# A change to a kernel

A Trainium2 kernel in raw Bass. Each change is traced through the code before it is run; then its result is given, and at the end why.

## The inputs

From the reference program:

~~~python
D_MODEL = 2048
BATCH = 1
SEQ = 256
DEPTH = 1
HEAD_DIM = 128
N_HEADS_A = 8
N_HEADS_B = 8
D_A = N_HEADS_A * HEAD_DIM
D_B = N_HEADS_B * HEAD_DIM
D_MIX = D_A + D_B
IDX_HEADS = 16
IDX_DIM = 64
DSA_TOPK_MAX = 256
MOBA_BLOCK = 256
MOBA_TOPK_MAX = 3
DSA_Q_CHUNK = 64
MOBA_Q_CHUNK = 16
RMS_EPS = 1e-6
NEG_INF = -1e30
COL_WIDTHS = [D_A, D_A, D_A, D_A,
              IDX_HEADS * IDX_DIM, IDX_DIM, IDX_HEADS,
              D_B, D_B, D_B, D_B]
D_IN = sum(COL_WIDTHS)
COL_SPLITS = [int(s) for s in np.cumsum(COL_WIDTHS)[:-1]]
D_MIX_2 = D_MODEL
RWKV_HEAD = 64
RWKV_WIDTH = D_MIX_2 // 2
RWKV_HEADS = RWKV_WIDTH // RWKV_HEAD
DECAY_LORA = 64
AAA_LORA = 64
GATE_LORA = 160
GN_EPS = 64e-5
QK_NOPE = 128
QK_ROPE = 64
V_HEAD = 128
MLA_WIDTH = D_MIX_2 - RWKV_WIDTH
MLA_HEADS = MLA_WIDTH // V_HEAD
Q_LORA = 512
KV_LORA = 512
ROPE_THETA = 10000.0
Q_BLOCK = 128
D_FF = 5632
CONV_W = 3
NORM_EPS = 1e-6
NEG_INF_2 = -1e30
D_IN_2 = sum(IN_SPLITS)
def setup_inputs(seed=0):
    out = dict(first_inputs(seed))
    for name, value in second_inputs(seed + 1).items():
        if name != "x":
            out[name + "_2"] = value
    return out
def setup_inputs(seed=0):
    import zlib
    import numpy as np
    out = dict(_drawn_inputs(seed))
    spreads = {}
    factors = {'b_ada': 5.589,
     'g_norm': 4.218,
     'q_norm_a': 8.0,
     'k_norm_a': 8.0,
     'k_norm_idx': 5.782,
     'q_norm_b': 8.0,
     'k_norm_b': 8.0,
     'rwkv_w2_2': 64.0,
     'rwkv_k_k_2': 27.481,
     'rwkv_gn_w_2': 16.184,
     'rwkv_gn_b_2': 45.61,
     'mla_q_norm_g_2': 8.0,
     'mla_kv_norm_g_2': 5.574,
     'ffn_conv_b_2': 27.61,
     'rwkv_k_a_2': 5.085,
     'rwkv_r_k_2': 3.729,
     'ffn_norm_g_2': 7.636}
    for name, (base, spread) in spreads.items():
        noise = np.random.default_rng([zlib.crc32(name.encode()), seed]).standard_normal(out[name].shape)
        drawn = base * np.exp(spread * noise) if base else spread * noise
        out[name] = jnp.asarray(drawn.astype(out[name].dtype))
    for name, factor in factors.items():
        out[name] = (out[name] * factor).astype(out[name].dtype)
    return out
~~~

## The kernel

This version passes the check below. Parts that the changes do not touch are left out, as marked.

~~~python
from contextlib import ExitStack
import numpy as np
import concourse.bass as bass
from concourse import mybir
F32 = mybir.dt.float32
F32R = mybir.dt.float32r
I32 = mybir.dt.int32
ALU = mybir.AluOpType
ACT = mybir.ActivationFunctionType
AX_X = mybir.AxisListType.X
ds = bass.ds
P = 128
L = 256
TT = L // P
D = 2048
KT = D // P
# ... lines 17 to 20 left out
IDX_COL = 4 * D_A
KW_COL = IDX_COL + IDX_HEADS * IDX_DIM
# ... lines 23 to 27 left out
NSLOT = 4
PK = 4
PIECES = KT // PK
CH = 512
# ... lines 32 to 92 left out
def build(nc, a, out):
    ctx = ExitStack()
    with ctx:
# ... lines 96 to 99 left out
        BANK = [ctx.enter_context(nc.psum_tensor(f"bank{i}", [P, 512], F32)) for i in range(8)]
# ... lines 101 to 105 left out
        WR = sb("WR", 4096, NSLOT, PK * CH)
        WL = sb("WL", 4096, NSLOT, PK * CH, dt=F32R)
        WH = sb("WH", 12288, 2, PK * CH, dt=F32R)
        HX = sb("HX", 16384, 2, KT, L, dt=F32R)
        HH, HL = HX[:, 0], HX[:, 1]
# ... lines 111 to 123 left out
        used = [0]
        def at(off, *shape):
# ... lines 126 to 128 left out
            used[0] = off + n
# ... lines 130 to 176 left out
        CA = at(4608, KT, 32)
        ada_w = [at(8192 + PK * CH * i, PK * CH) for i in range(4)]
        gate_sum = at(19200, CH)
        xT = at(0, KT, L)
        c_rows = at(16896, P)
        gate_row = at(22016, D)
        CW = at(24224, KT, 32)
# ... lines 184 to 215 left out
        HX2 = sb("HX2", 27088 + 13744, 2, KT, L, dt=F32R)
# ... lines 217 to 260 left out
        AH = sb("AH", 16384, 2, PK, L, dt=F32R)
        AL = sb("AL", 18432, 2, PK, L, dt=F32R)
# ... lines 263 to 265 left out
        HX3 = sb("HX3", 27088 + 11312, 2, KT, L, dt=F32R)
# ... lines 267 to 272 left out
        piece_done = sem("piece_done")
        lo_ready_dve = sem("lo_ready_dve")
        half_done = sem("half_done")
# ... lines 276 to 300 left out
        hi_ready, lo_ready, ht_ready, a_ready, c_wide = map(
            sem, ["hi_ready", "lo_ready", "ht_ready", "a_ready", "c_wide"])
# ... lines 303 to 428 left out
        n_wo = n_gate + KT
# ... lines 430 to 454 left out
        def tiles_of(n):
            return PK
        def nth(n):
            return n - sum(whole(m) for m in range(n))
        n_end = n_dn + 4 * (FT // PK)
# ... lines 460 to 465 left out
        def lows_before(n):
            split = [m for m in range(n) if not whole(m)]
            both = sum(shared(m) for m in split)
            return 2 * len(split) - both, both
        def low_part(eng, n, s, more, ready):
            w = (s, width_of(n), tiles_of(n))
            eng.wait_ge(hi_ready, more * 2 + (2 * nth(n) + s + 1))
            eng.tensor_tensor(half(WL, n % NSLOT, *w), half(WR, n % NSLOT, *w), half(WH, nth(n) % 2, *w),
# ... lines 474 to 490 left out
        def view(tensor, at_slot, width, k=PK):
            return tensor[:, at_slot, :].rearrange("p (k n) -> p k n", k=k)[:, :, 0:width]
        def half(tensor, at_slot, s, width, k):
            return view(tensor, at_slot, width, k)[:, s * k // 2:(s + 1) * k // 2, :]
        @block.sync
        def _(sp):
            def load(n, src, width, k=PK, shift=0):
                if n >= NSLOT or not isinstance(shift, int):
                    sp.wait_ge(piece_done, shift + (n - NSLOT + 1))
                sp.dma_start(view(WR, n % NSLOT, width, k), src).then_inc(piece_in[n % NSLOT], 16)
            def chunk(n, w, c0, width, shift=0):
                for q in range(PIECES):
                    src = w[q * PK * P:(q + 1) * PK * P, ds(c0, width)]
                    load(n + q, src.rearrange("(k p) n -> p k n", p=P), width, shift=shift)
            w_ada, w_in, w_out = a["w_ada"][0], a["w_in"][0], a["w_out"][0]
            def ada_row(n, k, c0):
                if n >= NSLOT:
                    sp.wait_ge(piece_done, n - NSLOT + 1)
                sp.dma_start(WR[:, n % NSLOT, :], w_ada[k * P:(k + 1) * P, c0:c0 + D]).then_inc(piece_in[n % NSLOT], 16)
            w_mod = w_ada[:, 0:2 * D].rearrange("(i k p) (h c n) -> i c p k h n", k=2, p=P, h=2, c=4)
            def ada_quarter(m, first, end):
                for i in range(first, end):
# ... lines 513 to 518 left out
            def in_piece(q, i):
                c0, width = ((KW_COL, P), (0, CH), (IDX_COL, CH), (CH, CH), (IDX_COL + CH, CH))[i]
                src = w_in[q * PK * P:(q + 1) * PK * P, c0:c0 + width]
                load(n_in + IN_PIECES * q + i, src.rearrange("(k p) n -> p k n", p=P), width)
# ... lines 523 to 531 left out
            for q in range(4):
                in_piece(q, 0)
                in_piece(q, 1)
                for i, (first, end) in enumerate(((0, 3), (3, 4), (4, 6))):
                    if q < 3:
                        ada_quarter(q + 1, first, end)
# ... lines 538 to 544 left out
            for k in range(KT):
# ... lines 546 to 554 left out
            def low_rank(n, name, p0, r0, r):
                sp.wait_ge(piece_done, n - NSLOT + 1)
# ... lines 557 to 559 left out
            for n, w, width in ((n_uq, w_uq, 2 * (DH + ROPE)), (n_ukv, w_ukv, 4 * DH)):
                for j in range(4):
                    load(n + j, w[:, j * width:(j + 1) * width].rearrange("(k p) n -> p k n", p=P), width)
            low_rank(n_g2, "rwkv_g2_2", 0, 0, P)
            low_rank(n_g2 + 1, "rwkv_g2_2", 0, P, 32)
            for m, (c, q) in enumerate(WO2_ORDER):
# ... lines 566 to 569 left out
                src = a["w_out_2"][0][q * PK * P:(q + 1) * PK * P, c * CH:(c + 1) * CH]
# ... lines 571 to 575 left out
            with sp.Fori(0, FT // PK) as i:
                for c in range(4):
                    src = wd[ds(i * (PK * P), PK * P), c * CH:(c + 1) * CH]
                    load(n_dn + c, src.rearrange("(k p) n -> p k n", p=P), CH, shift=i * PIECES)
            for s in range(2):
                for t in range(TT):
                    sp.wait_ge(fin_ready, TT * s + t + 1)
                    o = slice(s * D // 2, (s + 1) * D // 2)
# ... lines 584 to 586 left out
        def _(pool):
# ... lines 588 to 609 left out
            def lows(first, end):
                with pool.Fori(0, (end - first) // PIECES) as i:
                    for q in range(PIECES):
                        low(first + q, i * PIECES)
# ... lines 614 to 632 left out
            pool.wait_ge(piece_done, n_low)
# ... lines 634 to 649 left out
            pool.wait_ge(rk_ready, 1)
            pool.wait_ge(piece_done, n_g2)
            pool.wait_ge(kk_ready, 1)
            def fold(dst, src):
                own.link(pool.tensor_tensor(dst, src[:, 0:N], src[:, N:2 * N], ALU.add))
            def half_blocks(dst, compare):
                own.link(pool.affine_select(out=block_tmp, in_=head_ones, compare_op=compare, fill=0.0, base=0,
                                            pattern=[[1, P]], channel_multiplier=-1))
                fold(dst, block_tmp)
            half_blocks(below, ALU.is_gt)
            half_blocks(upto_diag, ALU.is_ge)
            def level_mask(dst, b, odd):
                own.link(pool.memset(block_tmp, 0.0))
                v = block_tmp.rearrange("p (j two m) -> p j two m", two=2, m=b)[:, :, odd, :]
                nb, at_row = P // (2 * b), (1 - odd) * b
                own.link(pool.memset(v, 1.0))
                own.link(pool.affine_select(out=v, in_=v, compare_op=ALU.is_ge, fill=0.0, base=-at_row,
                                            pattern=[[-2 * b, nb], [0, b]], channel_multiplier=1))
                own.link(pool.affine_select(out=v, in_=v, compare_op=ALU.is_ge, fill=0.0, base=at_row + b - 1,
                                            pattern=[[2 * b, nb], [0, b]], channel_multiplier=-1))
                fold(dst, block_tmp)
            level_mask(level0, 1, 0)
            for m in range(LEVELS):
                level_mask(level[m], 1 << m, 1)
            pool.memset(small[:, 508:509], 0.0).then_inc(scan_masks, 1)
            P_, S_ = Steps(pe_step, pe_names), Steps(pe_state, pe_state_names)
            D_, L_ = Steps(dve_step, dve_names), Steps(pool_step, pool_names)
            def below_level(m, s, c):
                if c >= 1:
                    P_.wait(pool, f"T{m}_{s}", c - 1)
                L_.mark(pool.tensor_tensor(LM[s][m - 1], LBr[c % 2][s][:, :, 1, :],
                                           level[m].unsqueeze(1).to_broadcast([P, 4, N]), ALU.mult), f"M{m}_{s}")
            for c in range(NCH):
                for s in range(2):
                    D_.wait(pool, f"LB_{s}", c)
                    below_level(1, s, c)
                    if c >= 2:
                        S_.wait(pool, f"U_{s}", c - 2)
                    z = Zi[c % 2][s]
                    L_.mark(pool.tensor_tensor(z, LBr[c % 2][s][:, :, 1, :], level[0].unsqueeze(1).to_broadcast([P, 4, N]),
                                               ALU.mult), f"Zm_{s}")
                    L_.wait(pool, f"Zm_{s}", c)
                    L_.mark(pool.tensor_tensor(z, z, I2.unsqueeze(1).to_broadcast([P, 4, N]), ALU.add), f"Z0_{s}")
                    for m in range(2, LEVELS):
                        below_level(m, s, c)
            own.link(pool.memset(head_sel, 0.0))
            for g in range(4):
                v = head_sel.rearrange("p (h m) -> p h m", h=2)
                own.link(pool.affine_select(out=v, in_=v, compare_op=ALU.not_equal, fill=1.0, base=-32 * g,
                                            pattern=[[-16, 2], [0, N]], channel_multiplier=1))
            pool.memset(small[:, 509:510], 0.0).then_inc(sel_set, 1)
            for g in range(4):
                k = slice(8 + 2 * g, 10 + 2 * g)
                pool.wait_ge(y_hi, g + 1)
                pool.tensor_tensor(HL[:, k, :], YMT[:, 2 * g:2 * g + 2, :], HH[:, k, :], ALU.subtract).then_inc(ht_ready, 1)
                if g == 1:
                    low(n_wo2)
            for m in range(1, PIECES):
                low(n_wo2 + m)
            lows(n_wo2 + PIECES, n_dn)
            lows(n_dn, n_end)
# ... lines 711 to 716 stand in the diff
                    pe.wait_ge(lo_ready_dve, more + (by_dve + 1))
                elif k % (pk // 2) == 0:
                    pe.wait_ge(lo_ready, more * (1 if shared(n) else 2) + (by_pool + k // (pk // 2) + 1))
            def done(k, last, pk=PK):
                if k == pk // 2 - 1:
                    last.then_inc(half_done, 1)
                elif k == pk - 1:
                    last.then_inc(piece_done, 1)
            def arrived(n):
                pe.wait_ge(piece_in[n % NSLOT], 16 * (n // NSLOT + 1))
            def product(out, stat, mov, start, stop):
# ... lines 728 to 745 stand in the diff
                    for k in range(pk):
                        kk = q * pk + k
                        begin(kk)
                        split(n + q, k, more, pk)
                        for f in range(width // P):
                            o = slice(f * P, (f + 1) * P)
                            last = product(BANK[2 * pair + f // 2][:, (f % 2) * L:(f % 2 + 1) * L],
                                           (wh[:, k, o], wl[:, k, o]), (HH[:, kk, :], HL[:, kk, :]),
                                           kk == 0 and f % 2 == 0, kk == KT - 1)
                        done(k, last, pk)
# ... lines 756 to 775 stand in the diff
                    o = slice(32 * g, 32 * g + 32)
                    last = pe.matmul(bank[o, :], CW[:, k, :], WR[:, n % NSLOT, g * CH:(g + 1) * CH], start=k == 0,
                                     stop=k == KT - 1)
                last.then_inc(piece_done, 1)
            def mod_piece(n):
                i = n % 8
                pe.wait_ge(ada_in[n % 4], 32 * (n // 4 + 1))
                if i == 0 and n >= 8:
                    pe.wait_ge(mod_ready, n // 8)
                for g in range(4):
                    o = slice(32 * g, 32 * g + 32)
                    last = pe.matmul(BANK[0][o, :], CA[:, 2 * i + g // 2, :], ada_w[n % 4][:, g * CH:(g + 1) * CH],
                                     start=i == 0, stop=i == 7)
                last.then_inc(ada_done, 1)
            def mod_cols(m):
                pe.wait_ge(row_took, m + 1)
                for j in range(4):
                    last = pe.matmul(BANK[0][:, 2 * j:2 * j + 2], mod_row[:, j * P:(j + 1) * P], half_col,
                                     start=True, stop=True)
                last.then_inc(mod_cols_ready, 1)
            def piece(n, q, token, first, width):
                if token:
                    i = (n - n_in) % IN_PIECES
                    if q == 3 and i == 3:
                        pe.wait_ge(act_took, 4)
                    elif q or i == 3:
                        pe.wait_ge(qsum_took, 4 * q + (2 if i == 3 else 0))
                wh, wl = view(WH, nth(n) % 2, width), view(WL, n % NSLOT, width)
                for k in range(PK):
                    kk = q * PK + k
                    if kk % 2 == 0:
                        pe.wait_ge(ht_ready, kk // 2 + 1)
                    split(n, k)
                    if token:
                        for t in range(TT):
                            o = slice(t * P, (t + 1) * P)
                            last = product(BANK[first + t][:, 0:width], (HH[:, kk, o], HL[:, kk, o]),
                                           (wh[:, k, :], wl[:, k, :]), k == 0, k == PK - 1)
                    else:
                        for f in range(width // P):
                            o = slice(f * P, (f + 1) * P)
                            last = product(BANK[first + f // 2][:, (f % 2) * L:(f % 2 + 1) * L],
                                           (wh[:, k, o], wl[:, k, o]), (HH[:, kk, :], HL[:, kk, :]),
                                           kk == 0 and f % 2 == 0, kk == KT - 1)
                    done(k, last)
            def to_feature(src, g, first, base, scaled=False):
                bank = BANK[first + (base + g) % 2]
                if base + g >= 2:
                    pe.wait_ge(xT_taken, 2 * (base + g - 1))
                for f in range(2):
                    for t in range(TT):
                        o = bank[:, f * L + t * P:f * L + (t + 1) * P]
                        x = src[:, t, (2 * g + f) * P:(2 * g + f + 1) * P]
                        last = (pe.matmul(o, x, diag[:, t, :], start=True, stop=True) if scaled else
                                pe.transpose(o, x, ident[:]))
                last.then_inc(xT_ready, 1)
            def all_to_feature(src, kt, first, base):
                for g in range(kt // 2):
                    to_feature(src, g, first, base)
            def taken(ht, *turn):
                def begin(kk):
                    if kk % 2 == 0:
                        if turn and kk // 2 + 2 < 8:
                            turn[0](kk // 2 + 2)
                        pe.wait_ge(ht_ready, ht + kk // 2 + 1)
                return begin
            pe.wait_ge(consts_set, 1)
            pe.wait_ge(c_in, 16)
            pe.transpose(BANK[7][:, 0:KT], c_rows[0:KT, :], ident[0:KT, 0:KT]).then_inc(cT_ready, 1)
# ... lines 845 to 865 left out
            for q in range(4):
                more = 8 * (q + 1)
                mod_cols(q)
                for i, (token, first, width) in enumerate(((False, 1, P), (True, 2, CH), (False, 4, CH), (True, 2, CH), (False, 6, CH))):
# ... lines 870 to 872 left out
                    piece(n_in + IN_PIECES * q + i, q, token, first, width)
# ... lines 874 to 893 left out
            def index_from(s):
                def begin(kk):
                    if kk % 2 == 1:
                        index_step(s + kk // 2)
                return begin
# ... lines 899 to 907 left out
            def first_heads(c):
                def begin(kk):
                    if kk == (6, 10)[c]:
                        if c == 0:
                            pe.wait_ge(kb_ready, 1)
                        turn_heads(0, c)
                return begin
            for b in range(2):
                for j in range(8):
# ... lines 917 to 919 left out
                    begin = lambda kk: None
                    if b == 0 and j in (2, 3):
                        begin = first_heads(j - 2)
                    elif b == 0 and j in (5, 6):
                        begin = index_from(8 * (j - 5))
                    tok_chunk(n_br + PIECES * j, j % 2, CH, more=b * (8 * PIECES), begin=begin)
# ... lines 926 to 952 left out
            def gate_chunk(g):
                o = slice(32 * g, 32 * g + 1)
# ... lines 955 to 974 left out
            def beside_out(c):
                if c == 0:
                    return y_turned
                def begin(kk):
                    if kk in (6, 10):
                        turn_x(2 * (c - 1) + (kk == 10), 16, 0)
                return begin
            for c in range(4):
                if c >= 2:
                    pe.wait_ge(x_updated, 2 * (c - 1))
                tok_chunk(n_wo + PIECES * c, c % 2, CH, begin=beside_out(c))
# ... lines 986 to 988 left out
            def last_turns(base, updated, ht):
                def begin(kk):
                    if kk in (4, 6):
                        turn_x(6 + (kk == 6), base, updated)
                    if kk % 2 == 0:
                        pe.wait_ge(ht_ready, ht + kk // 2 + 1)
                return begin
            pe.wait_ge(x_updated, 6)
            wide_chunk(n_wag, 6, 3 * P, begin=last_turns(16, 0, 16), hx=HX2)
            row_of(1, 1)
            pe.wait_ge(xT_taken, 2 * 24)
            for j in range(3):
                if j == 2:
                    pe.wait_ge(act_took, ACT_RKV + 2)
                tok_chunk(n_c + PIECES * j, (2, 1, 2)[j], C_WIDTH[j], hx=HX2)
            def rkv_chunk(i, j):
# ... lines 1005 to 1012 left out
                wide_chunk(n_rkv + PIECES * j, 4 * j, CH, more=i * (2 * PIECES), hx=HX2)
# ... lines 1014 to 1029 left out
            for g in range(4):
                if g == 2:
                    pe.wait_ge(xT_taken, 2 * 29)
                for f in range(2):
                    for q in range(2):
                        rows_ = slice(64 * q, 64 * q + 64)
# ... lines 1036 to 1040 left out
                else:
                    last.then_inc(piece_done, 2)
            pe.wait_ge(rw_small_took, 4)
            for part, (n, stride) in enumerate(((n_uq, 192), (n_uq + 2, 192), (n_ukv, 256), (n_ukv + 2, 256))):
# ... lines 1045 to 1065 left out
                width = stride - P
                for m in range(2):
                    for t in range(TT):
                        for k in range(4):
                            last = pe.matmul(BANK[2 + t][:, 2 * m * width:2 * (m + 1) * width].rearrange("p (h n) -> p h n", h=2),
# ... lines 1071 to 1073 left out
                    last.then_inc(piece_done, 1)
# ... lines 1075 to 1086 left out
            def gate_rank(g):
# ... lines 1088 to 1103 left out
                else:
                    last.then_inc(piece_done, 2)
# ... lines 1106 to 1122 left out
            halves = (slice(0, N), slice(N, P))
            chunk_of = lambda v, c: v[:, :, c * C:(c + 1) * C]
            def four(s, bank, c0, width, *terms):
                o = BANK[4 * s + bank][:, c0:c0 + 4 * width].rearrange("p (q n) -> p q n", q=4)
# ... lines 1127 to 1170 left out
                    elif m == 2:
                        AS_.wait(pe, f"P1_{s}", c)
                        D_.wait(pe, f"Z{LEVELS - 1}_{s}", c)
                        S_.mark(four(s, 2, 4 * N, N, (of_pair(Zi[par][s]), of_pair(P1[s]))), f"U_{s}")
                    elif m == 3:
                        AS_.wait(pe, f"U_{s}", c)
                        S_.mark(four(s, 2, 0, N, *([(of_pair(ST[s]), of_set(r_, s))] if c else []), (of_pair(Us[s]), lb(s, 0)),
                                     (of_pair(Vp[par][s]), ak(s, 0))), f"Y_{s}")
                if m == 3 and c < NCH - 1:
                    for s in range(2):
                        tok = lambda i: (lambda h, q: BKt[par][s][h, (4 * i + q) * N:(4 * i + q + 1) * N])
                        S_.mark(four(s, 3, 0, N, (tok(0), of_pair(Us[s])), (tok(1), of_pair(Vp[par][s]))), f"S_{s}")
            pe.wait_ge(ops_ready, 5)
            pe.wait_ge(scan_masks, 1)
            for c in range(NCH):
                par = c % 2
                products(c)
                for m in range(1, LEVELS):
                    for s in range(2):
                        L_.wait(pe, f"M{m}_{s}", c)
                        if m == 1:
                            D_.wait(pe, f"X0_{s}", c)
                        else:
                            A_.wait(pe, f"X{m - 1}_{s}", c)
                        if m == 4 and c >= 1:
                            DS_.wait(pe, f"Sum_{s}", c - 1)
                        P_.mark(four(s, 3, 0, N, (of_pair(LM[s][m - 1]), of_pair(Xi[s]))), f"T{m}_{s}")
                    if c >= 1 and m < 3:
                        state_step(m, c - 1)
                    for s in range(2):
                        D_.wait(pe, f"T{m}_{s}", c)
                        if m == 1:
                            L_.wait(pe, f"Z0_{s}", c)
                            D_.wait(pe, f"AK_{s}", c)
                        if m < LEVELS - 1:
                            P_.mark(four(s, 0, 0, N, (of_pair(Zi[par][s]), of_pair(T2[s]))), f"X{m}_{s}")
                        P_.mark(four(s, 1, 0, N, (of_pair(T2[s]), of_pair(Zi[par][s]))), f"Z{m}_{s}")
                    if c >= 1 and m == 3:
                        state_step(m, c - 1)
                    if c == NCH - 1 and m == 4:
                        state_step(1, c)
            for m in (2, 3):
                state_step(m, NCH - 1)
            for s in range(2):
                AS_.wait(pe, f"Y_{s}", NCH - 1)
            pe.wait_ge(g_copied, 4)
            for g in range(4):
                pe.matmul(BANK[g][:, :], head_ones, YR[:, 2 * g:2 * g + 2, :], start=True, stop=True) \
                    .then_inc(y_sum, 1)
            def y_squares():
                for g in range(4):
                    pe.wait_ge(y_sq, g + 1)
                    last = pe.matmul(BANK[0][32 * g:32 * g + 32, :], head_rows, YQ[:, 2 * g:2 * g + 2, :], start=True, stop=True)
                last.then_inc(y_sum, 1)
            def y_spread():
                pe.wait_ge(y_rstd_sq, 1)
                pe.wait_ge(sel_set, 1)
                for g in range(4):
                    o = slice(32 * g, 32 * g + 32)
                    pe.matmul(BANK[g][:, :], head_sel[o, :], y_scale[o, :], start=True, stop=True).then_inc(y_sum, 1)
            def out2_piece(m, begin=lambda kk: None):
# ... lines 1232 to 1246 stand in the diff
            def recurred(kk):
                if kk % 2 == 0:
                    pe.wait_ge(g_took, kk + 2)
            out2_piece(0, attended)
            y_squares()
            out2_piece(1, attended)
            y_spread()
            for m in range(2, 4):
                out2_piece(m)
            pe.wait_ge(y_normed, 2)
            for m in range(4, 6):
                out2_piece(m)
            for m in range(6, 8):
                out2_piece(m, recurred)
            for m in range(8, 4 * PIECES):
                if m == 12:
                    pe.wait_ge(x_updated, 8 + 4)
                if m in (9, 10, 11, 12, 13, 14):
                    turn_x(m - 9, 35, 8)
                out2_piece(m)
            def turns3(kk):
                last_turns(35, 8, 28)(kk)
                if kk == 12:
                    row_of(7, 2)
            def gate_up(i, begin=lambda kk: None):
                pe.wait_ge(raw_taken, i * 4 + RAW_C)
                wide_chunk(n_gu, 0, CH, more=i * (2 * PIECES), begin=begin, hx=HX3)
                if isinstance(i, int):
                    pe.wait_ge(row_ready_taken, 2)
                pe.wait_ge(up_taken, i * 4 + 1)
                wide_chunk(n_gu + PIECES, 4, CH, more=i * (2 * PIECES), hx=HX3)
            gate_up(0, begin=turns3)
            with pe.Fori(1, FF // CH) as i:
                gate_up(i)
            def down(g, first, final, more=0):
                pe.wait_ge(a_ready, more + (g + 1))
                for c in range(4):
                    if first and c % 2 == 0:
# ... lines 1285 to 1297 stand in the diff
                down(2, False, False, more=i * 2)
            down(9, False, False)
            down(10, False, True)
        @block.scalar
        def _(act):
            own = Chain(act, act_chain_s)
            act.dma_start(c_rows[0:KT, :], a["c"][0].rearrange("(a n) -> a n", n=P)).then_inc(c_in, 16)
            for t in range(TT):
                act.dma_start(X[:, t, :], a["x"][0, t * P:(t + 1) * P, :]).then_inc(x_in, 16)
            def high(n, more=0, first=lambda s: None):
                for s in range(2):
                    first(s)
                    if s == 0:
                        act.wait_ge(piece_in[n % NSLOT], more * (16 // NSLOT) + 16 * (n // NSLOT + 1))
                    if nth(n) >= 2 or not isinstance(more, int):
                        if s == 0:
                            act.wait_ge(half_done, more + (nth(n) - 1))
                        else:
                            act.wait_ge(piece_done, more + (SPLIT[nth(n) - 2] + 1))
                    w = (s, width_of(n + more if isinstance(more, int) else n), tiles_of(n))
                    act.activation(half(WH, nth(n) % 2, *w), half(WR, n % NSLOT, *w), ACT.Copy).then_inc(hi_ready, 1)
            def rest_then_next(n, more=0, following=True, rest=True):
                for q in (2, 3, 4, 5)[0 if rest else 2:4 if following else 2]:
                    high(n + q, more)
            def sqrt_of(dst, src):
                return act.activation(dst, src, ACT.Sqrt)
            def read_chunk(n, pair, dsts, func=ACT.Copy, more=0, width=CH, parts=P):
                act.wait_ge(piece_done, more + (n + PIECES))
                for t, dst in enumerate(dsts):
                    act.activation(dst, BANK[2 * pair + t][0:parts, 0:width], func).then_inc(act_took, 1)
            act.wait_ge(cT_ready, 1)
            act.activation(cs, BANK[7][:, 0:KT], ACT.Silu).then_inc(cs_ready, 1)
            act.wait_ge(rows_clear, 1)
            load_params(act, PARAMS[:18])
            act.wait_ge(x_in, 32)
            for t in range(TT):
                act.activation(XN[t], X[:, t, :], ACT.Square, accum_out=ss[:, t:t + 1]).then_inc(ssq_ready, 1)
            act.wait_ge(var_ready, 1)
            sqrt_of(rstd, rstd).then_inc(rstd_ready, 1)
            act.wait_ge(rstd_ready, 1)
            act.activation(XN[1], X[:, 1, :], ACT.Copy, scale=rstd[:, 1:2]).then_inc(xn_ready, 1)
            for g in range(8):
                act.wait_ge(xT_ready, g + 1)
                act.activation(xT[:, 2 * g:2 * g + 2, :].rearrange("p f n -> p (f n)"), BANK[4 + g % 2][:, :],
                               ACT.Copy).then_inc(xT_taken, 2)
            def take_feature(dsts, base, gains=None, first=4):
                for g in range(len(dsts) // 2):
                    act.wait_ge(xT_ready, base + g + 1)
                    for f in range(2):
                        k = 2 * g + f
                        act.activation(dsts[k], BANK[first + (base + g) % 2][:, f * L:(f + 1) * L], ACT.Copy,
                                       scale=gains[k] if gains else 1.0).then_inc(xT_taken, 1)
            def take_one(hf, g, base, ht, gains):
                act.wait_ge(xT_ready, base + g + 1)
                if g >= 2:
                    act.wait_ge(ht_ready, ht + g - 1)
                for f in range(2):
                    act.activation(hf[:, g % 2, f, :], BANK[4 + (base + g) % 2][:, f * L:(f + 1) * L], ACT.Copy,
                                   scale=gains[2 * g + f]).then_inc(xT_taken, 1)
            def take_split(hf, groups, base, ht, n, gains=None, biases=None):
                for g in range(groups):
# ... lines 1359 to 1372 left out
            for q in range(4):
# ... lines 1374 to 1382 left out
                if q == 3:
                    act.wait_ge(piece_done, n + 1)
# ... lines 1385 to 1389 left out
            def take_stage(i):
                act.wait_ge(piece_done, n_in + 3 * IN_PIECES + 2 * i + 2)
                for t in range(TT):
                    act.activation(stage[:, i, t, :], BANK[2 + t][:, :], ACT.Copy).then_inc(act_took, 1)
            def take_queries(j):
                act.wait_ge(piece_done, n_in + 3 * IN_PIECES + 2 * j + 3)
# ... lines 1396 to 1432 left out
            for b in range(2):
                more = b * (8 * PIECES)
                for j in range(8):
                    if b == 0 and j < 2:
                        continue
                    n, pair = n_br + PIECES * j, j % 2
                    scoring = b == 0 and j in (5, 6)
                    relus = lambda p: dict(first=lambda s: index_relu(8 * (j - 5) + 2 * p + s)) if scoring else {}
# ... lines 1441 to 1449 left out
                    if j < 4:
                        if j >= 2:
                            act.wait_ge(headT_ready, b * 4 + (j - 1))
                        read_chunk(n, pair, [stage[:, j % 2, t, :] for t in range(TT)], more=more)
                    elif j < 6:
                        read_chunk(n, pair, [V1[:, ds(b, 1), t, (j - 4) * CH:(j - 3) * CH].rearrange("p o n -> p (o n)")
                                             for t in range(TT)], more=more)
                    else:
                        read_chunk(n, pair, [Z1[:, ds(b, 1), t, (j - 6) * CH:(j - 5) * CH].rearrange("p o n -> p (o n)")
# ... lines 1459 to 1461 left out
            act.wait_ge(piece_done, n_gate)
            act.dma_start(gate_row, a["b_ada"][0:1, 2 * D:3 * D].to_broadcast([P, D])).then_inc(bgate_in, 16)
            def take_y(g):
                act.wait_ge(xT_ready, 8 + g + 1)
                act.activation(HH[:, 2 * g:2 * g + 2, :].rearrange("p k n -> p (k n)"), y_bank(g)[:, :],
                               ACT.Copy).then_inc(xT_taken, 2)
            def gate_then_high(h):
                if h in Y_TURNS:
                    take_y(Y_TURNS.index(h))
                if h == 2 * HEADS - 1:
                    act.wait_ge(piece_done, n_gate + KT)
# ... lines 1473 to 1490 left out
            gains2 = [col("attn_norm_g_2", k) for k in range(KT)]
# ... lines 1492 to 1512 left out
            for j in range(3):
                rest_then_next(n_c + PIECES * j)
                act.wait_ge(piece_done, n_c + PIECES * (j + 1))
# ... lines 1516 to 1535 left out
            def low_rank_out(r):
                if r % 4 < 3:
                    act.wait_ge(rw_small, r % 4 + 1)
                else:
                    act.wait_ge(piece_done, n_low + 2)
# ... lines 1541 to 1547 left out
            take_feature([KPT[:, k, :] for k in range(2)], 24, first=2)
            for q, name in enumerate(("mla_q_norm_g_2", "mla_kv_norm_g_2")):
                take_feature([CT[:, 4 * q + k, :] for k in range(4)], 25 + 2 * q, [col(name, k) for k in range(4)], first=2)
# ... lines 1551 to 1553 left out
            for part in range(4):
# ... lines 1555 to 1559 left out
                act.wait_ge(piece_done, n_uq + 2 * (part + 1))
# ... lines 1561 to 1583 left out
            def gate_out(g):
# ... lines 1585 to 1588 left out
                else:
                    act.wait_ge(piece_done, n_wo2)
# ... lines 1591 to 1628 left out
            for g in range(4):
                act.activation(HH[:, 8 + 2 * g:10 + 2 * g, :], YMT[:, 2 * g:2 * g + 2, :], ACT.Copy).then_inc(y_hi, 1)
# ... lines 1631 to 1647 left out
            gains3 = [col("ffn_norm_g_2", k) for k in range(KT)]
# ... lines 1649 to 1671 left out
            with act.Fori(0, FT // PK - 1) as i:
                rest_then_next(n_dn, i * PIECES)
            rest_then_next(n_dn + PIECES * (FT // PK - 1), following=False)
# ... lines 1675 to 1678 left out
        def _(dve):
            own = Chain(dve, dve_chain_s)
            def inverse_mean(dst, src, width, eps=EPS):
                own.link(dve.tensor_scalar(dst, src, 1.0 / width, eps, ALU.mult, ALU.add))
# ... lines 1683 to 1694 left out
            def split_one(hf, g, base, first, hx=HX):
                k = slice(first + 2 * g, first + 2 * g + 2)
                dve.wait_ge(xT_taken, 2 * (base + g + 1))
                own.link(dve.tensor_copy(hx[:, 0, k, :], hf[:, g % 2]))
                dve.tensor_tensor(hx[:, 1, k, :], hf[:, g % 2], hx[:, 0, k, :], ALU.subtract).then_inc(ht_ready, 1)
            def ht_split(hf, groups, base, first):
                for g in range(groups):
                    split_one(hf, g, base, first)
            def spread_c(dst):
                dve.tensor_copy(dst, cs.unsqueeze(2).to_broadcast([P, KT, 32])).then_inc(c_wide, 1)
# ... lines 1705 to 1720 left out
            for q in range(4):
                o = slice(4 * q, 4 * q + 4)
                dve.wait_ge(mod_cols_ready, q + 1)
                own.link(dve.tensor_tensor(two_rows(mod[:, 0:2 * KT])[:, :, o],
                                           BANK[0][:, 0:8].rearrange("p (j h) -> p h j", h=2),
                                           two_rows(col("b_ada", 0, 2 * KT))[:, :, o], ALU.add))
                dve.scalar_tensor_tensor(out=gs[:, o], in0=mod[:, KT + 4 * q:KT + 4 * q + 4], scalar=1.0,
                                         in1=col("g_norm", 4 * q, 4), op0=ALU.add, op1=ALU.mult).then_inc(mod_ready, 1)
                for g in (2 * q, 2 * q + 1):
                    k = slice(2 * g, 2 * g + 2)
                    dve.wait_ge(x_scaled, 2 * (g + 1))
                    own.link(dve.tensor_copy(HH[:, k, :], xT[:, k, :]))
                    dve.tensor_tensor(HL[:, k, :], xT[:, k, :], HH[:, k, :], ALU.subtract).then_inc(ht_ready, 1)
                if q < 3:
                    if q:
                        dve.wait_ge(qsum_took, 4 * q)
                    for i in range(2):
                        dve.wait_ge(piece_done, n_in + IN_PIECES * q + 2 * i + 2)
# ... lines 1739 to 1819 left out
            dve.wait_ge(piece_done, n_gate)
# ... lines 1821 to 1825 left out
            def split_y(g):
                k = slice(2 * g, 2 * g + 2)
                dve.wait_ge(xT_taken, 2 * (8 + g + 1))
                dve.tensor_tensor(HL[:, k, :], y_bank(g)[:, :].rearrange("p (k n) -> p k n", k=2), HH[:, k, :],
# ... lines 1830 to 1845 left out
            for c in range(4):
# ... lines 1847 to 1849 left out
                dve.wait_ge(piece_done, n_wo + PIECES * (c + 1))
# ... lines 1851 to 1898 left out
            dve.wait_ge(piece_done, n_wag + PIECES)
# ... lines 1900 to 1931 left out
            with dve.Fori(0, 3) as i:
                own.enter(i, 6)
                for j in range(2):
                    dve.wait_ge(piece_done, i * (2 * PIECES) + (n_rkv + PIECES * (j + 1)))
# ... lines 1936 to 1949 left out
            dve.wait_ge(piece_done, n_low)
# ... lines 1951 to 2059 left out
            for g in range(4):
# ... lines 2061 to 2064 left out
                k = slice(2 * g, 2 * g + 2)
                own.link(dve.tensor_tensor(two(YR, g), two(YR, g), two(G, g), ALU.mult))
                own.link(dve.tensor_copy(HH[:, k, :], YR[:, k, :]))
                dve.tensor_tensor(HL[:, k, :], YR[:, k, :], HH[:, k, :], ALU.subtract).then_inc(g_took, 2)
            for c in range(4):
                dve.wait_ge(piece_done, n_wo2 + WO2_END[c])
# ... lines 2071 to 2084 left out
            def split_hidden(g, dyn=None):
                tile = AC[:, PK * g:PK * (g + 1), :] if dyn is None else AC[:, ds(dyn * (2 * PK) + PK * g, PK), :]
                own.link(dve.tensor_copy(AH[:, g % 2], tile))
                dve.tensor_tensor(AL[:, g % 2], tile, AH[:, g % 2], ALU.subtract).then_inc(a_ready, 1)
# ... lines 2089 to 2094 left out
            def gate_up(i):
                dve.wait_ge(piece_done, i * (2 * PIECES) + (n_gu + PIECES))
# ... lines 2097 to 2118 left out
                dve.wait_ge(piece_done, i * (2 * PIECES) + (n_gu + 2 * PIECES))
# ... lines 2120 to 2134 left out
            with dve.Fori(0, 4) as i:
                own.enter(i, 2)
                for g in (2, 3):
                    down_lows(g - 1, i * 2)
                    dve.wait_ge(piece_done, i * (2 * PIECES) + (n_dn + PIECES * (g - 1)))
# ... lines 2140 to 2142 left out
            dve.wait_ge(piece_done, n_dn + PIECES * 9)
            split_hidden(10)
            down_lows(10)
            for c in range(4):
                dve.wait_ge(piece_done, n_end - 3 + c)
# ... lines 2148 to 2153 left out
            for s in range(2):
                for t in range(TT):
                    o = slice(s * D // 2, (s + 1) * D // 2)
# ... lines 2157 to 2177 left out
~~~

## The check

Each version is built for the chip and then run in the instruction-level simulator with its race detector on. The run must end, and the outputs must be finite and agree with the reference within bounds. A version can fail by a data race, a semaphore race, a deadlock, NaN or inf, wrong values, a read of memory that it has not written, or a refusal by the build. The simulator fills memory that was never written with NaN and refuses most reads of bytes that still belong to an earlier tile.

## Change 1, to the kernel above

~~~diff
--- before.py
+++ after.py
@@ -711,6 +711,8 @@
         CONSTS = 1 + 4 + 2 * HEADS + 1
         @block.tensor
         def _(pe):
+            def highs(n, s, more=0):
+                pe.wait_ge(hi_ready, more * 2 + (2 * nth(n) + s + 1))
             def split(n, k, more=0, pk=PK):
                 by_pool, by_dve = lows_before(n)
                 if k == pk // 2 and shared(n):
@@ -728,18 +730,32 @@
                 pe.matmul(out, stat[0], mov[0], start=start, stop=False, skip_group_check=True)
                 pe.matmul(out, stat[0], mov[1], start=False, stop=False, skip_group_check=True)
                 return pe.matmul(out, stat[1], mov[0], start=False, stop=stop, skip_group_check=True)
-            def tok_chunk(n, pair, width, more=0, begin=lambda kk: None, rot=0, hx=HX):
+            def high_product(out, hx, kk, t, w, start):
+                o = slice(t * P, (t + 1) * P)
+                pe.matmul(out, hx[:, 0, kk, o], w, start=start, stop=False, skip_group_check=True)
+                return pe.matmul(out, hx[:, 1, kk, o], w, start=False, stop=False, skip_group_check=True)
+            def low_product(out, hx, kk, t, w, stop):
+                return pe.matmul(out, hx[:, 0, kk, t * P:(t + 1) * P], w, start=False, stop=stop, skip_group_check=True)
+            def used(s, last):
+                last.then_inc(half_done if s == 0 else piece_done, 1)
+            def tok_chunk(n, pair, width, more=0, begin=lambda kk: None, hx=HX):
                 for q in range(PIECES):
                     wh, wl = view(WH, nth(n + q) % 2, width), view(WL, (n + q) % NSLOT, width)
-                    for k in range(PK):
-                        kk = q * PK + k
-                        begin(kk)
-                        split(n + q, k, more)
-                        for t in range(TT):
-                            o = slice(t * P, (t + 1) * P)
-                            last = product(BANK[2 * pair + t][:, 0:width], (hx[:, 0, (kk + rot) % KT, o], hx[:, 1, (kk + rot) % KT, o]),
-                                           (wh[:, k, :], wl[:, k, :]), kk == 0, kk == KT - 1)
-                        done(k, last)
+                    for s in range(2):
+                        ks = range(s * PK // 2, (s + 1) * PK // 2)
+                        for k in ks:
+                            kk = q * PK + k
+                            begin(kk)
+                            if k == ks[0]:
+                                highs(n + q, s, more)
+                            for t in range(TT):
+                                last = high_product(BANK[2 * pair + t][:, 0:width], hx, kk, t, wh[:, k, :], kk == 0)
+                        split(n + q, ks[0], more)
+                        for k in ks:
+                            kk = q * PK + k
+                            for t in range(TT):
+                                last = low_product(BANK[2 * pair + t][:, 0:width], hx, kk, t, wl[:, k, :], kk == KT - 1)
+                        used(s, last)
             def feat_chunk(n, pair, width, more=0, begin=lambda kk: None, pk=PK):
                 for q in range(KT // pk):
                     wh, wl = view(WH, nth(n + q) % 2, width, pk), view(WL, (n + q) % NSLOT, width, pk)
@@ -756,20 +772,24 @@
             def wide_chunk(n, first, width, more=0, begin=lambda kk: None, hx=HX):
                 for q in range(PIECES):
                     wh, wl = view(WH, nth(n + q) % 2, width), view(WL, (n + q) % NSLOT, width)
-                    for k in range(PK):
-                        kk = q * PK + k
-                        begin(kk)
-                        split(n + q, k, more)
-                        for f0 in range(0, width // P, 2):
-                            pair = range(f0, min(f0 + 2, width // P))
-                            for f in pair:
-                                pe.matmul(BANK[(first + f) % 8][:, :].rearrange("p (h n) -> p h n", h=2),
-                                          wh[:, k, f * P:(f + 1) * P], hx[:, :, kk, :],
-                                          start=kk == 0, stop=False, skip_group_check=True)
-                            for f in pair:
+                    for s in range(2):
+                        ks = range(s * PK // 2, (s + 1) * PK // 2)
+                        for k in ks:
+                            kk = q * PK + k
+                            begin(kk)
+                            if k == ks[0]:
+                                highs(n + q, s, more)
+                            for f in range(width // P):
+                                last = pe.matmul(BANK[(first + f) % 8][:, :].rearrange("p (h n) -> p h n", h=2),
+                                                 wh[:, k, f * P:(f + 1) * P], hx[:, :, kk, :],
+                                                 start=kk == 0, stop=False, skip_group_check=True)
+                        split(n + q, ks[0], more)
+                        for k in ks:
+                            kk = q * PK + k
+                            for f in range(width // P):
                                 last = pe.matmul(BANK[(first + f) % 8][:, 0:L], wl[:, k, f * P:(f + 1) * P], hx[:, 0, kk, :],
                                                  start=False, stop=kk == KT - 1, skip_group_check=True)
-                        done(k, last)
+                        used(s, last)
             def ada_piece(n, k, bank):
                 arrived(n)
                 for g in range(4):
@@ -1232,15 +1252,21 @@
                 c, q = WO2_ORDER[m]
                 n = n_wo2 + m
                 wh, wl = view(WH, nth(n) % 2, CH), view(WL, n % NSLOT, CH)
-                for k in range(PK):
-                    kk = q * PK + k
-                    begin(kk)
-                    split(n, k)
-                    for t in range(TT):
-                        o = slice(t * P, (t + 1) * P)
-                        last = product(BANK[(4, 6, 0, 6)[c] + t][:, :], (HH[:, kk, o], HL[:, kk, o]),
-                                       (wh[:, k, :], wl[:, k, :]), kk == KT // 2, kk == KT // 2 - 1)
-                    done(k, last)
+                for s in range(2):
+                    ks = range(s * PK // 2, (s + 1) * PK // 2)
+                    for k in ks:
+                        kk = q * PK + k
+                        begin(kk)
+                        if k == ks[0]:
+                            highs(n, s)
+                        for t in range(TT):
+                            last = high_product(BANK[(4, 6, 0, 6)[c] + t][:, :], HX, kk, t, wh[:, k, :], kk == KT // 2)
+                    split(n, ks[0])
+                    for k in ks:
+                        kk = q * PK + k
+                        for t in range(TT):
+                            last = low_product(BANK[(4, 6, 0, 6)[c] + t][:, :], HX, kk, t, wl[:, k, :], kk == KT // 2 - 1)
+                    used(s, last)
             def attended(kk):
                 if kk % 2 == 0:
                     pe.wait_ge(ht_ready, 24 + (kk - 8) // 2 + 1)
@@ -1285,13 +1311,22 @@
                         pe.wait_ge(*((raw_taken, RAW_C + FT) if c == 0 else (up_taken, FT + 1)))
                     n = n_dn + 4 * g + c
                     wh, wl = view(WH, nth(n) % 2, CH), view(WL, n % NSLOT, CH)
-                    for k in range(PK):
-                        split(n, k, more * PIECES)
-                        for t in range(TT):
-                            o = slice(t * P, (t + 1) * P)
-                            last = product(BANK[2 * c + t][:, :], (AH[:, g % 2, k, o], AL[:, g % 2, k, o]),
-                                           (wh[:, k, :], wl[:, k, :]), first and k == 0, final and k == PK - 1)
-                        done(k, last)
+                    for s in range(2):
+                        ks = range(s * PK // 2, (s + 1) * PK // 2)
+                        highs(n, s, more * PIECES)
+                        for k in ks:
+                            for t in range(TT):
+                                o = slice(t * P, (t + 1) * P)
+                                pe.matmul(BANK[2 * c + t][:, :], AH[:, g % 2, k, o], wh[:, k, :],
+                                          start=first and k == 0, stop=False, skip_group_check=True)
+                                last = pe.matmul(BANK[2 * c + t][:, :], AL[:, g % 2, k, o], wh[:, k, :],
+                                                 start=False, stop=False, skip_group_check=True)
+                        split(n, ks[0], more * PIECES)
+                        for k in ks:
+                            for t in range(TT):
+                                last = pe.matmul(BANK[2 * c + t][:, :], AH[:, g % 2, k, t * P:(t + 1) * P], wl[:, k, :],
+                                                 start=False, stop=final and k == PK - 1, skip_group_check=True)
+                        used(s, last)
             down(0, True, False)
             with pe.Fori(0, 4) as i:
                 down(1, False, False, more=i * 2)
~~~

### Trace

1. Hunks in order.
 - `highs(n, s, more)`: a new PE wait on `hi_ready`.
 - `high_product`, `low_product`, `used`: `product` cut in two; `used` increments `half_done` or `piece_done`.
 - `tok_chunk`: per half (two k), highs then lows, into `BANK[2*pair+t]`; the `rot` parameter is gone.
 - `wide_chunk`: same cut, banks `(first+f)%8`.
 - `out2_piece`: same cut, banks `(4,6,0,6)[c]+t`, `hx=HX`.
 - `down`: same cut with `AH`/`AL`, banks `2*c+t`.

2. Count in `highs`. Is `more*2 + (2*nth(n)+s+1)` the right value? The subtracting engine waits for exactly this in `low_part` before it reads the same half of WH, and `high` on ACT adds 1 per half, two per split piece. First split piece, nth 0: 1 for s=0, 2 for s=1. A middle trip of `gate_up`, i=3: more=24, so 48 is added; each trip has 8 pieces of two halves, 16, and 3 trips give 48. `down` passes `more*PIECES` with more=i*2; i=3 gives 24 pieces, 48 halves, matching two g of four pieces per trip. For `tok_chunk` with b=1, more=32 and 64 halves are added. The counts agree.

3. Which bytes does that wait cover? ACT writes `half(WH, nth(n)%2, s, width, k)`, tiles `s*k//2` to `(s+1)*k//2`: k 0,1 for s=0 and 2,3 for s=1. `ks` is (0,1) then (2,3). The high matmuls read only `wh[:, k]` of that half plus hx. The wait is on the producing ACT instruction's own increment, so WH has landed.

4. WL and WR share offset 4096, so the low part overwrites the raw weight in place. Could a high product read those bytes? It does not; in the changed loops only `low_product` and the low matmuls of `wide_chunk` and `down` read `wl`, after `split(n, ks[0], ...)`. With ks[0]=0 the branch `k % (pk//2) == 0` waits for `lo_ready` at `by_pool+1`; with ks[0]=2 it waits for `lo_ready_dve` if shared, else `lo_ready` at `by_pool+2`. In the old loop k=1 and k=3 met no branch, so no wait was dropped.

5. Buffer release. The old `done` incremented `half_done` at k=1 and `piece_done` at k=3; `used(0,last)` and `used(1,last)` give the same one each. `last` is the half's final low matmul. The Trainium skill's TensorE page states that MATMULs start and complete in program order, so the increment covers the highs issued before it. ACT overwrites WH half 0 for nth+2 after `half_done >= more + (nth(n)-1)`, half 1 after `piece_done`. The other reader of WH, the subtraction, is ordered by `lo_ready` into PE before that increment. WR is reloaded only after `piece_done >= n-NSLOT+1`, which follows the last low read of WL. Both releases hold.

6. Accumulation in `tok_chunk`: kk=0, t=0 starts bank 2*pair, t=1 starts bank 2*pair+1; the second matmul of each has start=False. The lows have start=False and stop only at kk=15. A middle trip, q=2, s=1 (kk 10, 11), neither starts nor stops. Each t has its own bank, so no `first_mm` clears another group's bits, as the PSUM page of the Trainium skill requires.

7. `wide_chunk`: each f has its own bank. The start matmul writes 2×256 = 512 columns, the whole bank, then lows add into columns 0 to 255. For width 3P, first 6: banks 6, 7, 0, distinct. Issuing all four highs before the lows keeps each bank's own order.

8. `out2_piece`: start at kk=8, stop at kk=7. The printed `attended` waits `24+(kk-8)//2+1`, so each chunk begins with q=2; start falls on s=0, k=0, once per t. `HX[:, 0]` is HH and `HX[:, 1]` is HL, so operands are the old ones.

9. `down`: start is `first and k == 0`, only on the AH high; the AL matmul adds. Stop is on `final and k == 3` of the low. The `a_ready` wait stays ahead of the c loop, and AH's reuse waits on `piece_done`, after the last low.

10. Do the moved `begin(kk)` calls create a cycle or change a read? Even kk is always the first of a half, so `taken`, `first_heads` (6, 10), `last_turns` (4, 6), `turns3` (12), `attended` and `recurred` keep their place, after the previous half's lows. Only odd kk move: `index_from` calls `index_step` at odd kk, now ahead of kk-1's low products. Could it hang? ACT calls `first(s)`, an `index_relu`, ahead of some highs. Step h on PE comes after `highs` for half h, a condition the former `lo_ready` already implied. The moved low products signal nobody until the end of the half, which followed step h before as well. No new edge precedes the index step. The body of `index_step` is left out.

11. Was a PSUM release hidden in the stronger wait at the start of a piece? The first matmul now waits for ACT's high but not the subtraction. The Trainium skill bars GpSimd from PSUM, so the pool engine cannot itself be the bank's last reader; the DVE share is on k=2, after the start. Printed chunk starts have their own waits: `x_updated` for `n_wo`, `xT_taken` and `act_took` for `n_c`, `raw_taken` and `up_taken` for `gate_up`. For `out2_piece(0)`, banks 4 to 7 were last read by the scan; PE waits `AS_` on `Y_s`, `D_` on the last `Z`, and bank 0 waits `y_normed`. The lines before the `n_br` and `n_rkv` chunks are left out.

12. Names. The local `used` shadows the build's list `used = [0]` only inside the PE function; `at` keeps its own closure. `rot` is passed in no printed call. `product` and `done` remain for `feat_chunk` and `piece`. Loop variables `s` and `ks` clash with no parameter. Dtypes, shapes and memories of every matmul are as before.

13. Weighing. No printed line gives a fault. The riskiest new access is the high matmul's read of WH before the low is ready, closed by `pe.wait_ge(hi_ready, more * 2 + (2 * nth(n) + s + 1))`; summation order changes only at rounding level. What remains is a bank release or a `rot` call in left-out lines. The forecast is that the version passes.

Verdict before the run: it passes the check (chance of passing: 90 in 100).

### Result

The version passed the check. It also gave the right result on a Trainium2 chip.

## Why change 1 passed

A near version failed with a data race:

~~~text
RaceCondition: Single-core race (core 0)
WRITE(WH_52) without proper synchronization with prior op READ(WH_52) which is Pool instruction #74, but this WRITE is only synchronized with Pool instructions through #73.
Prior Instruction I-743 :  PL TensorTensor wait:S[hi_ready]>=R[Pool_tmp_740] out=[dt.float32r@WL_51_set:[[8192, 128], [1, 1024]]] in=[dt.float32@WR_50_set:[[8192, 128], [1, 1024]], dt.float32r@WH_52_set:[[4096, 128], [1, 1024]]] op=AluOpType.subtract  update:S[lo_ready]++1
[cut]
~~~

From that version to this one:

~~~diff
--- before.py
+++ after.py
@@ -737,10 +737,6 @@
             def low_product(out, hx, kk, t, w, stop):
                 return pe.matmul(out, hx[:, 0, kk, t * P:(t + 1) * P], w, start=False, stop=stop, skip_group_check=True)
-            def high_used(s, last):
-                if s == 0:
-                    last.then_inc(half_done, 1)
             def used(s, last):
-                if s == 1:
-                    last.then_inc(piece_done, 1)
+                last.then_inc(half_done if s == 0 else piece_done, 1)
             def tok_chunk(n, pair, width, more=0, begin=lambda kk: None, hx=HX):
                 for q in range(PIECES):
@@ -755,5 +751,4 @@
                             for t in range(TT):
                                 last = high_product(BANK[2 * pair + t][:, 0:width], hx, kk, t, wh[:, k, :], kk == 0)
-                        high_used(s, last)
                         split(n + q, ks[0], more)
                         for k in ks:
@@ -789,5 +784,4 @@
                                                  wh[:, k, f * P:(f + 1) * P], hx[:, :, kk, :],
                                                  start=kk == 0, stop=False, skip_group_check=True)
-                        high_used(s, last)
                         split(n + q, ks[0], more)
                         for k in ks:
@@ -1268,5 +1262,4 @@
                         for t in range(TT):
                             last = high_product(BANK[(4, 6, 0, 6)[c] + t][:, :], HX, kk, t, wh[:, k, :], kk == KT // 2)
-                    high_used(s, last)
                     split(n, ks[0])
                     for k in ks:
@@ -1329,5 +1322,4 @@
                                 last = pe.matmul(BANK[2 * c + t][:, :], AL[:, g % 2, k, o], wh[:, k, :],
                                                  start=False, stop=False, skip_group_check=True)
-                        high_used(s, last)
                         split(n, ks[0], more * PIECES)
                         for k in ks:
~~~

ACT refills half 0 of a WH buffer two split pieces later, after `act.wait_ge(half_done, more + (nth(n) - 1))`. That half has two earlier readers: PE's high matmuls, and the subtraction in `low_part`, which on Pool is the message's TensorTensor. ACT shows no wait of its own for the subtraction, so `half_done` must stand for both.

It does. `used(s, last)` puts `last.then_inc(half_done if s == 0 else piece_done, 1)` on the half's final low matmul, which PE issues after `split(n, ks[0], ...)` has waited for `lo_ready`. PE's queue completes matmuls in order, as the TensorE page states, so the increment follows the highs too. Half 1 is released the same way by `piece_done`, with `lo_ready_dve` for a shared piece.

The near version called `high_used(s, last)` before `split`, so `half_done` rose once the highs were done, whatever Pool was doing. The message shows the result: a write of WH ordered only through Pool #73, while #74, the subtract that updates `lo_ready`, may still be reading it. The message does not name the writer; it is likely ACT's Copy in `high`. Which of the four changed loops was running is not shown.

The deciding rule comes from the code: a release must follow every reader for which the writer has no other wait. The near version on a chip: not run.

The trace in hindsight. The forecast was right. Step 5 decided it: it named the subtraction as WH's other reader and closed it by `lo_ready` before the increment, which is the line the near version broke. Step 13 ranked another access as riskiest, the high matmul's early read of WH, though that wait is also needed. Step 7's last sentence is false as worded: a half of a 512-wide piece issues eight highs before its lows, four for each k, and in each bank the second k's high now precedes the first k's low. The start matmul first and the stop matmul last are kept, which is enough, and step 13 does grant that the summation order changes. Step 8's chunk order and step 11's bank releases lean on left-out lines, among them `WO2_ORDER` and the starts of the `n_br` and `n_rkv` chunks; step 10 leaves `index_step` unseen. The pass settles the doubts about a `rot` call, a hang and those bank releases for the simulator, and the chip run gave the right result.

To carry over. When a product is split so that part of it runs before another engine's result is awaited, check that the increment releasing a shared source buffer still sits after the wait that covers that other engine's read.
